# A change to a kernel

A Trainium2 kernel in raw Bass. Each change is traced through the code before it is run; then its result is given, and at the end why.

## The inputs

From the reference program:

~~~python
D_MODEL = 1024
BATCH = 1
SEQ = 512
DEPTH = 1
EPS = 1e-6
NEG_INF = -1e30
FORCE_SCORE = 1e4
N_BRANCH = 3
GMLP_WIDTH = 1024
GMLP_GROUPS = 4
GMLP_GROUP_DIM = GMLP_WIDTH // GMLP_GROUPS
GMLP_CHUNK = 128
NSA_HEADS = 16
NSA_KV_GROUPS = 4
NSA_HEAD_DIM = 64
NSA_HPG = NSA_HEADS // NSA_KV_GROUPS
NSA_Q_WIDTH = NSA_HEADS * NSA_HEAD_DIM
NSA_KV_WIDTH = NSA_KV_GROUPS * NSA_HEAD_DIM
CMP_BLOCK = 32
CMP_STRIDE = 16
CMP_HIDDEN = 256
SEL_BLOCK = 64
SEL_TOP_N = 16
WINDOW = 512
NSA_Q_CHUNK = 64
RNN_WIDTH = 1024
RNN_HEADS = 16
RNN_HEAD_DIM = RNN_WIDTH // RNN_HEADS
CONV_WIDTH = 4
LRU_C = 8.0
D_FF = -(-8 * D_MODEL // (3 * 256)) * 256
IN_SPLITS = (GMLP_WIDTH, GMLP_WIDTH, NSA_Q_WIDTH, 6 * NSA_KV_WIDTH, N_BRANCH * NSA_HEADS, RNN_WIDTH, RNN_WIDTH, N_BRANCH * D_MODEL)
D_IN = sum(IN_SPLITS)
DEPTH_2 = 2
HEAD_DIM = 64
N_HEADS_A = 8
N_HEADS_B = 8
N_KV_HEADS_B = 2
DILATED_BRANCHES = ((128, 1), (512, 4), (2048, 16))
WINDOW_B = 128
REL_BUCKETS = 32
RWKV_HEAD = 64
def setup_inputs(seed=0):
    out = dict(first_inputs(seed))
    for name, value in second_inputs(seed + 1).items():
        if name != "x":
            out[name + "_2"] = value
    return out
def setup_inputs(seed=0):
    import zlib
    import numpy as np
    out = dict(_drawn_inputs(seed))
    spreads = {}
    factors = {'gmlp_ln_b': 2.707,
     'nsa_pe_k': 8.0,
     'rnn_ba': 4.947,
     'rnn_bx': 3.595,
     'attn_sink_2': 8.0,
     'rk_gn_w_2': 2.744,
     'rk_gn_b_2': 6.57,
     'rk_w1_2': 6.127,
     'rk_w2_2': 5.954}
    for name, (base, spread) in spreads.items():
        noise = np.random.default_rng([zlib.crc32(name.encode()), seed]).standard_normal(out[name].shape)
        drawn = base * np.exp(spread * noise) if base else spread * noise
        out[name] = __import__('jax').numpy.asarray(drawn.astype(out[name].dtype))
    for name, factor in factors.items():
        out[name] = (out[name] * factor).astype(out[name].dtype)
    return out
~~~

## The kernel

This version passes the check below. Parts that the changes do not touch are left out, as marked.

~~~python
import math
from contextlib import ExitStack
import numpy as np
import concourse.bass as bass
from concourse import mybir
F32 = mybir.dt.float32
F32R = mybir.dt.float32r
ALU = mybir.AluOpType
ACT = mybir.ActivationFunctionType
AX = mybir.AxisListType
P = 128
S = 512
D = 1024
NB = D // P
QT = S // P
PIECE = 2048
ROOM = 53200
RING = 3
# ... lines 19 to 22 left out
NFF = DFF // P
MLP = 4096
NMLP = MLP // P
NH = 16
NCMP = 31
CH = 64
NCH = S // CH
LEVELS = (2, 4, 8, 16, 32)
DECAY = math.exp(-0.5)
# ... lines 32 to 47 left out
class Engine:
    def __init__(self, sem):
        self.sem, self.count, self.queue, self.met = sem, 0, [], {}
    def wait(self, *tokens):
        for t in tokens:
            if t is None:
                continue
            if isinstance(t, list):
                self.wait(*t)
            elif self.met.get(id(t[0]), 0) < t[1]:
                self.met[id(t[0])] = t[1]
                self.queue.append(lambda e, t=t: e.wait_ge(t[0], t[1]))
    def do(self, fn, *tokens):
        self.wait(*tokens)
        self.count += 1
        self.queue.append(lambda e: fn(e).then_inc(self.sem, 1))
        return (self.sem, self.count)
    def quiet(self, fn, *tokens):
        self.wait(*tokens)
        self.queue.append(fn)
    def dma(self, out, in_, sem, value, *tokens):
        self.wait(*tokens)
        self.queue.append(lambda e: e.dma_start(out, in_).then_inc(sem, 16))
        return (sem, value)
    def now(self):
        return (self.sem, self.count)
class Core:
    pass
def program(nc, I, out, dbg=None):
    stop = dbg["stop"] if dbg else None
    with ExitStack() as ctx:
        names = iter(range(10 ** 6))
        def semaphore(name):
            return ctx.enter_context(nc.semaphore(f"{name}{next(names)}"))
        psum = [ctx.enter_context(nc.psum_tensor(f"bank{i}", [P, 512], F32)) for i in range(8)]
        pe, act, dve, pool, sp = (Engine(semaphore(n)) for n in ("pe", "act", "dve", "pool", "sp"))
        top = [0]
        levels = []
        def region(level, size, *splits):
# ... lines 87 to 90 left out
            for n in splits:
                pairs.append([sub.enter_context(nc.sbuf_tensor(f"{part}{next(names)}", [P, n], F32R))
# ... lines 93 to 98 left out
            levels.append((sub, sub.enter_context(nc.sbuf_tensor(f"arena{next(names)}", [P, size], F32)), own + size, size))
            top[0] = 0
            return pairs
        def alloc(n):
            arena, size = levels[-1][1], levels[-1][3]
            a = arena[:, top[0]:top[0] + n]
            top[0] += n
            assert top[0] <= size, (top[0], size)
            return a
        def alloc3(a, b):
            return alloc(a * b).rearrange("p (a b) -> p a b", b=b)
        def barrier():
            tokens = [e.now() for e in (pe, act, dve, pool)]
            for e in (pe, act, dve, pool):
                e.wait(tokens)
        def load(pairs, *tokens):
            s = semaphore("ld")
            for dst, src in pairs:
                pool.dma(dst, src, s, 0, *tokens)
            return (s, 16 * len(pairs))
        region(0, RING * PIECE + NVEC + 5 * P + 4 + NB * S)
        ring_t = alloc(RING * PIECE)
        slots = [ring_t[:, i * PIECE:(i + 1) * PIECE] for i in range(RING)]
        slot_sem = [semaphore("w") for _ in range(RING)]
# ... lines 123 to 128 left out
        def issue(token):
# ... lines 130 to 133 left out
            sp.dma(slots[i % RING][:, 0:n], I[name][:, a:a + n], slot_sem[i % RING], 0, token)
# ... lines 135 to 153 left out
        for _ in range(RING):
            issue(None)
        bank_free = [None] * 8
        turn = [0]
        def bank():
            i = turn[0] % ROT
            turn[0] += 1
            return i, psum[i], bank_free[i]
        def mm(out_, lhsT, rhs, start, stop_, last, *tokens):
            if last:
                return pe.do(lambda e: e.matmul(out_, lhsT, rhs, start=start, stop=stop_, skip_group_check=True), *tokens)
            return pe.quiet(lambda e: e.matmul(out_, lhsT, rhs, start=start, stop=stop_, skip_group_check=True), *tokens)
        def tr(out_, in_, ident_, last, *tokens):
            if last:
                return pe.do(lambda e: e.transpose(out_, in_, ident_), *tokens)
            return pe.quiet(lambda e: e.transpose(out_, in_, ident_), *tokens)
# ... lines 170 to 196 left out
        def gemm_split(name, nblocks, kt, parts, rhs_token, evac, each=None):
            n = 0
            for nb in range(nblocks):
                i, ps, free = bank()
                for k in range(kt):
# ... lines 202 to 208 left out
                    last = k == kt - 1 or n % 8 == 7 or (each is not None and nb == nblocks - 1)
# ... lines 210 to 244 left out
        vec, at = {}, 0
# ... lines 246 to 248 left out
        ident = alloc(P)
        tri = alloc(P)
        ones = alloc(P)
        bd = alloc(P)
        bdm = alloc(P)
        eps = alloc(4)
        c_tok = load([(vec_t, I["vecs"][:, :]), (ident, I["ident"][:, :]), (tri, I["tri"][:, :]), (bd, I["bd"][:, :])])
# ... lines 256 to 259 left out
        xT = alloc3(NB, S)
        x_tok = load([(xT, I["xT"].rearrange("(k p) t -> p k t", p=P))])
        region(1, None)
        for e in (pe, act, dve, pool):
            e.wait(c_tok, k1, k2, k3, x_tok)
# ... lines 265 to 301 left out
        def copy(eng, dst, src, *tokens):
            if eng is act:
                return act.do(lambda e: e.activation(dst, src, ACT.Copy), *tokens)
            return eng.do(lambda e: e.tensor_copy(dst, src), *tokens)
        def turns(nb):
            return act if nb % 2 else dve
        def stopped(name, ap):
            if stop == name:
                barrier()
                shape = dbg["out"]
                s = semaphore("dbg")
                sp.dma(shape, ap, s, 16, [e.now() for e in (pe, act, dve, pool)])
                sp.wait((s, 16))
# ... lines 315 to 330 left out
        T.vec = vec
        T.I = I
        T.alloc = alloc
        T.alloc3 = alloc3
        T.bank = bank
        T.mm = mm
        T.tr = tr
# ... lines 338 to 341 left out
        T.ring_t = ring_t
        T.copy = copy
        T.psum = psum
        T.bank_free = bank_free
        T.xT = xT
        T.ident = ident
# ... lines 348 to 351 left out
        T.load = load
# ... lines 353 to 355 left out
        T.eps = eps
# ... lines 357 to 366 left out
        T.semaphore = semaphore
        T.bd = bd
        T.bdm = bdm
# ... lines 370 to 383 left out
        s = semaphore("out")
        sp.dma(out.rearrange("(k p) t -> p k t", p=P), xT, s, 16, t)
        sp.wait((s, 16))
        assert state["at"] == len(pieces)
        emit()
def layer1(g):
    pe, act, dve, pool, vec, I = g.pe, g.act, g.dve, g.pool, g.vec, g.I
    alloc, alloc3, bank, mm, tr, gemm, take, release = g.alloc, g.alloc3, g.bank, g.mm, g.tr, g.gemm, g.take, g.release
    copy, psum, bank_free, xT, ident, top = g.copy, g.psum, g.bank_free, g.xT, g.ident, g.top
# ... lines 393 to 415 left out
    v_tok = act.now()
# ... lines 417 to 431 left out
        i, ps, free = bank()
# ... lines 433 to 438 left out
        bank_free[i] = a
        dve.do(lambda e, fb=fb: e.tensor_tensor(yA[:, fb, :], yA[:, fb, :], uT[:, fb, :], ALU.mult), a)
# ... lines 441 to 460 left out
    def kv_evac(nb, ps, t):
        eng = act if nb % 2 else dve
        what, half = nb // 2, nb % 2
        for gi in range(2):
            grp = 2 * half + gi
            src = ps[64 * gi:64 * gi + 64, :]
            if what < 2:
                dst = (kc2, vc2)[what]
                t2 = copy(eng, dst[0:64, grp, :], src, t)
                t2 = copy(eng, dst[64:128, grp, 0:S - 1], src[:, 1:S], t)
            else:
                dst = (ks, kw)[what - 2]
                t2 = copy(eng, dst[0:64, 0, grp, :], src, t)
                t2 = copy(eng, dst[64:128, 1, grp, :], src, t)
# ... lines 475 to 479 left out
    i, ps, free = bank()
# ... lines 481 to 486 left out
    bank_free[i] = t = copy(dve, gT[0:48, :], ps[0:48, :], t)
    i, ps, free = bank()
    for qt in range(QT):
        t = tr(ps[:, qt * 48:qt * 48 + 48], gT[0:48, qt * P:(qt + 1) * P], ident[0:48, 0:48], qt == QT - 1, free, t)
    bank_free[i] = act.do(lambda e, ps=ps: e.activation(gat, ps[:, 0:192].rearrange("p (a b) -> p a b", b=48), ACT.Sigmoid), t)
# ... lines 492 to 498 left out
    w2 = alloc(4 * 64).rearrange("p (a b c) -> p a b c", a=2, b=2)
    w2_tok = g.load([(w2, I["w_cmp2"].rearrange("p (a b c) -> p a b c", a=2, b=2))])
    for kind in range(2):
        src = (kc2, vc2)[kind]
        for hb in range(2):
# ... lines 504 to 514 left out
            bank_free[i] = act.do(lambda e, ps=ps, c=c: e.activation(hid[:, c, 0:124], ps[:, 0:124], ACT.Gelu_apprx_tanh,
                                                                     bias=peb[:, c:c + 1]), a)
    h2 = act.now()
    i, ps, free = bank()
# ... lines 519 to 521 left out
    bank_free[i] = copy(dve, kc[64:128, :], ps[0:64, 0:124], t)
    i, ps, free = bank()
# ... lines 524 to 527 left out
    bank_free[i] = kc_tok = copy(dve, vcS[0:NCMP, :, :], ps[0:NCMP, 0:256].rearrange("p (a b) -> p a b", b=64), t)
# ... lines 529 to 563 left out
    def scores(h, br, buf):
# ... lines 565 to 572 left out
        for qt, n, i, ps, t, m in tiles:
            dve.do(lambda e, ps=ps, qt=qt: e.tensor_tensor(ps[:, qt * P:(qt + 1) * P], ps[:, qt * P:(qt + 1) * P],
                                                           g.tri, ALU.add), t)
            dve.wait(dve.now(), Pb_free[buf])
            maxima.append(dve.do(lambda e, ps=ps, n=n, m=m: e.tensor_reduce(m[:, 0:1], ps[:, 0:n], AX.X, ALU.max, negate=True)))
        done = []
        for (qt, n, i, ps, t, m), a in zip(tiles, maxima):
# ... lines 580 to 611 left out
        i, ps, free = bank()
# ... lines 613 to 616 left out
        bank_free[i] = c = copy(dve, PT[j][0:NCMP, :], ps[0:NCMP, :], t, PT_free[j])
# ... lines 618 to 620 left out
    o_free = [None, None]
    for n, (h, br) in enumerate(jobs):
# ... lines 623 to 628 left out
        last = values(h, br, n % 2, ready, o)
# ... lines 630 to 650 left out
    for dst, name in ((bda, "rnn_wa"), (bdx, "rnn_wx")):
# ... lines 652 to 687 left out
        for w, dst, bias in ((bda, rr, "rnn_ba"), (bdx, ii, "rnn_bx")):
# ... lines 689 to 724 left out
    x_tok = g.load([(xT, I["xT"].rearrange("(k p) t -> p k t", p=P))])
# ... lines 726 to 735 left out
    for c in range(3):
# ... lines 737 to 741 left out
        def add(n, ps, t):
# ... lines 743 to 760 left out
    pool.wait(x_tok)
    t = g.rstd_of(mo, r, act.now(), dve.now())
    x_tok = g.add_normed(mo, vec["g_post_mix"], r, t)
# ... lines 764 to 767 left out
    half = NFF // 2
# ... lines 769 to 771 left out
    sg = [alloc(S) for _ in range(2)]
# ... lines 773 to 779 left out
        free = pe.now()
# ... lines 781 to 800 left out
def mlp(g, layer):
    act, dve, pe = g.act, g.dve, g.pe
    half = NMLP // 2
# ... lines 804 to 815 left out
        free = pe.now()
# ... lines 817 to 827 left out
def attention2(g):
    pe, act, dve, pool, vec, I = g.pe, g.act, g.dve, g.pool, g.vec, g.I
    alloc, alloc3, bank, mm, tr, gemm, take, release = g.alloc, g.alloc3, g.bank, g.mm, g.tr, g.gemm, g.take, g.release
    copy, psum, bank_free, xT, ident, top = g.copy, g.psum, g.bank_free, g.xT, g.ident, g.top
# ... lines 832 to 837 left out
        pool.do(lambda e, q=q: e.memset(q[0:64, 1], 0.0))
        pool.do(lambda e, q=q: e.memset(q[64:128, 0], 0.0))
# ... lines 840 to 849 left out
    for half in range(2):
        i, ps, free = bank()
        t = mm(ps[0:16, :], tab[0:32, :], oh[0:32, half * 512:half * 512 + 512], True, True, True, free, ld)
        bank_free[i] = b_tok = copy(dve, bv[0:16, half * 512:half * 512 + 512], ps[0:16, :], t)
    s_b = g.semaphore("bv")
# ... lines 855 to 859 left out
    def evac(nb, ps, t):
# ... lines 861 to 867 left out
        for gi in range(2):
            for c in range(2):
                t2 = copy(eng, kb[64 * c:64 * c + 64, c, gi, :], ps[64 * gi:64 * gi + 64, :], t)
# ... lines 871 to 873 left out
    i, ps, free = bank()
# ... lines 875 to 879 left out
    bank_free[i] = copy(dve, VB, ps[:, :].rearrange("p (a b) -> p a b", b=P), t)
    ws = [take("w_va", 512) for _ in range(NB)]
    for qt in range(QT):
        i, ps, free = bank()
        for k in range(NB):
            t = mm(ps[:, :], hT[:, k, qt * P:(qt + 1) * P], ws[k][0], k == 0, k == NB - 1, k == NB - 1, free, ws[k][1])
        bank_free[i] = copy(g.turns(qt), VA[:, qt, :], ps[:, :], t)
# ... lines 887 to 891 left out
    bt_sem = [g.semaphore("bt") for _ in range(2)]
# ... lines 893 to 902 left out
    def bias(h):
# ... lines 904 to 906 left out
        pool.dma(b, src, bt_sem[h % 2], 0, BT_free[h % 2], bv_tok)
        return pool.do(lambda e: e.tensor_tensor(b, b, mA if h < 8 else mB, ALU.add), (bt_sem[h % 2], 16 * (h // 2 + 1)), mk)
    bias_tok = [None] * 18
    bias_tok[0] = bias(0)
    def scores(h, buf):
# ... lines 912 to 914 left out
        for qt in range(QT):
            a0, a1 = keys(h, qt)
# ... lines 917 to 919 left out
        for qt, n, off, i, ps, t, pb in tiles:
            bank_free[i] = a = dve.do(lambda e, ps=ps, n=n, off=off, pb=pb: e.tensor_tensor(
                pb, ps[:, 0:n], BT[h % 2][:, 896 - off - n:896 - off][:, ::-1], ALU.add), t, bias_tok[h], Pb_free[buf])
            a = dve.do(lambda e, pb=pb, qt=qt: e.tensor_reduce(m[:, 0, qt:qt + 1], pb, AX.X, ALU.max), a)
        BT_free[h % 2] = a
        if h >= 8:
            a = dve.do(lambda e: e.tensor_tensor(m[:, 0, :], m[:, 0, :], sink[:, h - 8:h - 7].broadcast_to((P, QT)), ALU.max), a, ld)
        a = dve.do(lambda e: e.tensor_scalar(m[:, 1, :], m[:, 0, :], -1.0, None, ALU.mult), a)
        for qt, n, off, i, ps, t, pb in tiles:
            b = act.do(lambda e, pb=pb, qt=qt: e.activation(pb, pb, ACT.Exp, bias=m[:, 1, qt:qt + 1], accum_out=m[:, 2, qt:qt + 1]), a)
        if h >= 8:
            b = act.do(lambda e: e.activation(m[:, 3, :], m[:, 1, :], ACT.Exp, bias=sink[:, h - 8:h - 7]), a)
        return b
    def weights(h, buf, b):
        m = nm[:, buf, :].rearrange("p (c q) -> p c q", q=QT)
        if h >= 8:
            b = dve.do(lambda e: e.tensor_tensor(m[:, 2, :], m[:, 2, :], m[:, 3, :], ALU.add), b)
        a = dve.do(lambda e: e.reciprocal(m[:, 4, :], m[:, 2, :]), b)
        out = []
        for qt in range(QT):
            pb = Pb[buf][:, qt, slice(*keys(h, qt))]
            out.append(dve.do(lambda e, pb=pb, qt=qt: e.tensor_scalar(pb, pb, m[:, 4, qt:qt + 1], None, ALU.mult), a))
        return out
    def values(h, buf, tok, o, free_o):
        b0 = 64 * (h % 2)
        tiles = []
        for kt in range(QT):
            qs = [qt for qt in range(QT) if keys(h, qt)[0] <= kt * P < keys(h, qt)[1]]
            a0, a1 = qs[0] * P, (qs[-1] + 1) * P
            i, ps, free = bank()
            for qt in qs:
                t = tr(ps[:, qt * P:(qt + 1) * P], Pb[buf][:, qt, kt * P:(kt + 1) * P], ident, qt == qs[-1], free, tok)
            j = n_pt[0] % NPT
            n_pt[0] += 1
            bank_free[i] = c = copy(act, PT[j][:, a0:a1], ps[:, a0:a1], t, PT_free[j])
            tiles.append((kt, j, a0, a1, c))
        Pb_free[buf] = t
        for kt, j, a0, a1, c in tiles:
            V = VA[:, kt, h * 64:h * 64 + 64] if h < 8 else VB[:, kt, (h - 8) // 4 * 64:(h - 8) // 4 * 64 + 64]
            PT_free[j] = last = mm(o[b0:b0 + 64, a0:a1], V, PT[j][:, a0:a1], kt == 0, kt == QT - 1, True, c,
                                   free_o if kt == 0 else None)
        return last
    ready = weights(0, 0, scores(0, 0))
    o_free = [None, None]
    for h in range(NH):
        if h + 1 < NH:
            bias_tok[h + 1] = bias(h + 1)
            nxt = scores(h + 1, (h + 1) % 2)
        o = psum[6 + (h // 2) % 2]
        last = values(h, h % 2, ready, o, o_free[(h // 2) % 2] if h % 2 == 0 else None)
        if h % 2 == 1:
            o_free[(h // 2) % 2] = o_tok = copy(act, oT[:, h // 2, :], o[:, :], last)
# ... lines 972 to 978 left out
    u, r = alloc3(NB, S), alloc(S)
    g.splitting(slots, "w_ao")
    o_tok = [g.split(oT[:, k, :], *(p[:, k * S:(k + 1) * S] for p in os_)) for k in range(NB)]
    g.gemm_split("w_ao", NB, NB, lambda k: [p[:, k * S:(k + 1) * S] for p in os_], lambda k: o_tok[k],
                 lambda nb, ps, t: copy(g.turns(nb), u[:, nb, :], ps[:, :], t))
    t = g.rstd_of(u, r, act.now(), dve.now())
    g.add_normed(u, vec["norm_g"][:, 8:16], r, t)
    if g.stopped("x3", xT):
# ... lines 987 to 990 left out
    if g.stopped("x4", xT):
        g.state["stopped"] = True
        return
    g.barrier()
def rwkv(g):
    g.region(1, 3 * NB * S + 6 * S)
    pe, act, dve, pool, vec, I = g.pe, g.act, g.dve, g.pool, g.vec, g.I
    alloc, alloc3, bank, mm, tr, gemm = g.alloc, g.alloc3, g.bank, g.mm, g.tr, g.gemm
    copy, psum, bank_free, xT, ident, top = g.copy, g.psum, g.bank_free, g.xT, g.ident, g.top
    top[0] = g.base
    rT, kT, vT = alloc3(NB, S), alloc3(NB, S), alloc3(NB, S)
    tw, ta, tg = alloc3(2, S), alloc3(2, S), alloc3(2, S)
# ... lines 1003 to 1008 stand in the diff
    raw = [alloc(S) for _ in range(2)]
    raw_free = [None, None]
    mp, mn = vec["mu_prev"], vec["mu_next"]
    g.splitting(slots, "w_rw", "w_ra", "w_rg1", "w_rr", "w_rk", "w_rv")
    z_tok = pool.do(lambda e: e.memset(hT[:, :, 0:1], 0.0), pool.now())
    z_tok = pool.do(lambda e: e.memset(hT[:, :, S + 1:S + 2], 0.0), z_tok)
    a = dve.do(lambda e: e.tensor_tensor(own, mp, mn, ALU.add))
    own_tok = dve.do(lambda e: e.tensor_scalar(own, own, -1.0, 1.0, ALU.mult, ALU.add), a)
    t = g.rstd_of(xT, r)
    h_tok = g.normed(xT, vec["norm_g"][:, 32:40], hT[:, :, 1:S + 1], r, t)
    used = [None] * NB
    def mixed(c):
        out = []
        for k in range(NB):
            m, q = 8 * c + k, raw[k % 2]
            a = act.do(lambda e, k=k, m=m, q=q: e.activation(q, hT[:, k, 1:S + 1], ACT.Copy, scale=own[:, m:m + 1]),
                       h_tok, z_tok, own_tok, raw_free[k % 2])
            a = dve.do(lambda e, k=k, m=m, q=q: e.scalar_tensor_tensor(q, hT[:, k, 0:S], mp[:, m:m + 1], q, ALU.mult, ALU.add), a)
            a = dve.do(lambda e, k=k, m=m, q=q: e.scalar_tensor_tensor(q, hT[:, k, 2:S + 2], mn[:, m:m + 1], q, ALU.mult, ALU.add), a)
            raw_free[k % 2] = t = g.split(q, *(p[:, k * S:(k + 1) * S] for p in mix), a, used[k])
            out.append(t)
        return out
    def halves(dst, ps, f, t):
        act.do(lambda e: e.activation(dst[0:64, 0, :], ps[0:64, :], f), t)
        return act.do(lambda e: e.activation(dst[64:128, 1, :], ps[64:128, :], f), t)
    for c, name, nblocks, evac in (
            (1, "w_rw", 1, lambda nb, ps, t: halves(tw, ps, ACT.Tanh, t)),
            (4, "w_ra", 1, lambda nb, ps, t: halves(ta, ps, ACT.Copy, t)),
            (5, "w_rg1", 2, lambda nb, ps, t: act.do(lambda e: e.activation(tg[:, nb, :], ps[:, :], ACT.Sigmoid), t)),
            (0, "w_rr", NB, lambda nb, ps, t: copy(act, rT[:, nb, :], ps[:, :], t)),
            (2, "w_rk", NB, lambda nb, ps, t: copy(act, kT[:, nb, :], ps[:, :], t)),
            (3, "w_rv", NB, lambda nb, ps, t: copy(act, vT[:, nb, :], ps[:, :], t))):
        m_tok = mixed(c)
        used = [None] * NB
        g.gemm_split(name, nblocks, NB, lambda k: [p[:, k * S:(k + 1) * S] for p in mix], lambda k: m_tok[k], evac, used)
    g.barrier()
    g.region(2, None)
# ... lines 1046 to 1086 stand in the diff
    def norm_rows(b):
        a = dve.do(lambda e: e.tensor_scalar(kk, kT[:, b, :], vec["k_k"][:, b:b + 1], None, ALU.mult))
        s = act.do(lambda e: e.activation(t1, kk, ACT.Square), a)
        i, ps, free = bank()
        t = mm(ps[:, :], g.bd, t1, True, True, True, free, s)
        bank_free[i] = s = act.do(lambda e, ps=ps: e.activation(t2, ps[:, :], ACT.Sqrt), t)
# ... lines 1093 to 1162 stand in the diff
                half = slice(64 * hh, 64 * hh + 64)
                m_tok = dve.do(lambda e, half=half, prod=prod, hh=hh, cs2=cs2: e.tensor_tensor(
                    LT[half, cs2, half], prod[0:64, :, 0, hh, :], strict[0:64].unsqueeze(1).broadcast_to((64, 2, CH)), ALU.mult), t)
            mk_tok = dve.do(lambda e, prod=prod, cs2=cs2: e.tensor_tensor(
                MK[64:128, cs2, :].rearrange("p c (h t) -> p c h t", h=2), prod[64:128, :, 0, :, :],
                strict[64:128].unsqueeze(1).unsqueeze(1).broadcast_to((64, 2, 2, CH)), ALU.mult), t)
            bank_free[i] = dve.do(lambda e, prod=prod, cs2=cs2: e.tensor_tensor(
                o.MR[:, cs2, :].rearrange("p c (h t) -> p c h t", h=2), prod[:, :, 1, :, :],
                upto.unsqueeze(1).unsqueeze(1).broadcast_to((P, 2, 2, CH)), ALU.mult), t)
            yield
# ... lines 1173 to 1190 stand in the diff
            for q in range(2):
                i, ps, free = bank()
                for c in range(4):
                    t = tr(ps[:, c * P:(c + 1) * P], XT[:, 4 * q + c, :], ident, c == 3, free, xts[q])
                bank_free[i] = c_tok = copy(act, X[:, 4 * q:4 * q + 4, :], ps[:, :].rearrange("p (a b) -> p a b", b=P), t, y_used)
                xs.append(c_tok)
                yield
            for q in range(2):
                i, ps, free = bank()
# ... lines 1200 to 1213 stand in the diff
                yield
        for q in range(2):
            i, ps, free = bank()
            for c in range(4):
# ... lines 1218 to 1250 stand in the diff
            u_free = t = mm(ps[:, 0:P], o.XT[:, ch, :], U, True, True, True, free, a)
            sv = copy(dve, o.SAV[0:64, ch, 0:64], ps[0:64, 0:64], t)
            bank_free[i] = sv = copy(dve, o.SAV[0:64, ch, 64:128], ps[64:128, 64:128], t)
            yield
            i, ps, free = bank()
            for hh in range(2):
                h0 = 64 * hh
# ... lines 1258 to 1264 stand in the diff
            sb = []
            for hh in range(2):
                h0 = 64 * hh
                blk = Sb[h0:h0 + 64, h0:h0 + 64]
                if first:
# ... lines 1270 to 1281 stand in the diff
        yield
        bank_free[i] = a = dve.do(lambda e, ps=ps: e.tensor_tensor(oS, oS, ps[:, :], ALU.subtract), t)
        s = act.do(lambda e: e.activation(q1, oS, ACT.Square), a)
        yield
        i, ps, free = bank()
        t = mm(ps[:, :], g.bdm, q1, True, True, True, free, s)
        yield
        bank_free[i] = s = act.do(lambda e, ps=ps: e.activation(q2, ps[:, :], ACT.Sqrt, bias=g.eps[:, 1:2]), t)
        yield
        a = dve.do(lambda e: e.reciprocal(q2, q2), s)
# ... lines 1292 to 1298 stand in the diff
        if d == 0:
            bank_free[i] = a = dve.do(lambda e, ps=ps: e.tensor_tensor(ysum, oS, ps[:, :], ALU.mult), a, t)
# ... lines 1301 to 1316 stand in the diff
    g.barrier()
    if g.stopped("y6", yT):
# ... lines 1319 to 1330 stand in the diff
        return
    g.barrier()
    mlp(g, 1)
def _fm(w):
    k, n = w.shape
    return np.ascontiguousarray(w.reshape(k // P, P, n // P, P).transpose(1, 2, 0, 3).reshape(P, -1))
def _tm(w):
    k, n = w.shape
    return np.ascontiguousarray(w.reshape(k // P, P, n // 512, 512).transpose(1, 2, 0, 3).reshape(P, -1))
def _vec(v):
    return v.reshape(-1, P).T
def _bucket(rel):
# ... lines 1343 to 1346 left out
def _constants():
    c = {}
    f = np.float32
    c["ident"] = np.eye(P, dtype=f)
    i = np.arange(P)
    c["tri"] = np.where(i[None, :] <= i[:, None], 0.0, NEG).astype(f)
    c["bd"] = np.kron(np.eye(2), np.ones((64, 64))).astype(f)
    pos = np.arange(S).reshape(QT, P).T[:, :, None]
    end = np.arange(NCMP)[None, None, :] * 16 + 31
    c["cneg"] = np.where(end <= pos, 0.0, NEG).astype(f).reshape(P, -1)
# ... lines 1357 to 1364 left out
    s, t = np.arange(CH)[:, None], np.arange(CH)[None, :]
# ... lines 1366 to 1371 left out
    c["starts"] = (np.arange(S) % CH > 0).astype(f).reshape(1, -1)
    return c
def _layout(x):
    a = {n: np.asarray(v) for n, v in x.items()}
    o = _constants()
    o["xT"] = np.ascontiguousarray(a["x"][0].T)
# ... lines 1378 to 1389 left out
    for c in range(3):
        parts = [_fm(mg[:, c * D:(c + 1) * D]).reshape(P, NB, 1024), _fm(br[c]).reshape(P, NB, 1024)]
# ... lines 1392 to 1394 left out
    fi = _fm(np.stack([fi[:, :DFF].reshape(D, NFF, P), fi[:, DFF:].reshape(D, NFF, P)], 2).reshape(D, -1))
# ... lines 1396 to 1403 left out
    for layer in range(2):
        for j in range(2):
            half = slice(j * MLP // 2, (j + 1) * MLP // 2)
            o[f"w_m1{layer}{j}"] = _fm(a["mlp_w1_2"][layer][:, half])
            o[f"w_m2{layer}{j}"] = _fm(a["mlp_w2_2"][layer][half])
# ... lines 1409 to 1415 left out
    o["rk2"] = np.ascontiguousarray(np.concatenate(
        [a["rk_w2_2"][0].reshape(P, D), a["rk_a2_2"][0].reshape(P, D), a["rk_g2_2"][0, 0], a["rk_g2_2"][0, 1]], 1))
# ... lines 1418 to 1420 left out
    o["rnn_wa"], o["rnn_wx"] = a["rnn_wa"][0], a["rnn_wx"][0]
    src = {"g_pre_mix": "g_pre_mix", "g_post_mix": "g_post_mix", "g_pre_ffn": "g_pre_ffn", "g_post_ffn": "g_post_ffn",
           "conv_w": "rnn_conv_w", "conv_b": "rnn_conv_b", "rnn_ba": "rnn_ba", "rnn_bx": "rnn_bx",
           "rnn_lam": "rnn_lam", "pe_k": "nsa_pe_k", "pe_v": "nsa_pe_v", "norm_g": "norm_g_2",
           "mu_prev": "rk_mu_prev_2", "mu_next": "rk_mu_next_2", "k_k": "rk_k_k_2", "k_a": "rk_k_a_2",
           "r_k": "rk_r_k_2", "gn_w": "rk_gn_w_2", "gn_b": "rk_gn_b_2", "w0": "rk_w0_2", "a0": "rk_a0_2"}
    o["vecs"] = np.ascontiguousarray(np.concatenate([_vec(a[src[n]]) for n, _ in VECS], 1))
    return o
def kernel(**inputs):
    import concourse.bacc as bacc
    from concourse.bass_utils import run_bass_kernel_spmd
    nc = bacc.Bacc("TRN2", target_bir_lowering=False, num_devices=1)
# ... lines 1433 to 1438 stand in the diff
    r = run_bass_kernel_spmd(nc, [{f"in_{n}": a for n, a in arrays.items()}], core_ids=[0])
    return np.ascontiguousarray(r.results[0]["out_0"].T)[None]
~~~

## The check

Each version is built for the chip and then run in the instruction-level simulator with its race detector on. The run must end, and the outputs must be finite and agree with the reference within bounds. A version can fail by a data race, a semaphore race, a deadlock, NaN or inf, wrong values, a read of memory that it has not written, or a refusal by the build. The simulator fills memory that was never written with NaN and refuses most reads of bytes that still belong to an earlier tile. The race detector takes semaphore waits and drains, with what follows from them, as order. Queue order serves between TensorE's matmuls and transposes, except in the row-tile case below; on another engine it does not order a compute instruction's write after an earlier compute instruction's read, whatever the distance. It also counts as data races, when nothing orders them, two engines on one PSUM bank and 32-partition quadrant, reads included; two matmuls from different row tiles of one tiling mode into one bank and quadrant; and two Pool instructions in which different Q7 cores both read or both write the same 16 partitions, the cores being counted from each operand's start partition. A wait on an engine's compute instruction covers its earlier compute instructions. Most reads of SBUF or PSUM bytes last written under another tensor's name are refused, padding included.

## Change 1, to the kernel above

~~~diff
--- before.py
+++ after.py
@@ -1003,6 +1003,8 @@
     for q in (tw, ta):
         pool.do(lambda e, q=q: e.memset(q[0:64, 1, :], 0.0))
         pool.do(lambda e, q=q: e.memset(q[64:128, 0, :], 0.0))
+    x_sem = g.semaphore("kept")
+    x_tok = pool.dma(I["kept_x"].rearrange("(k p) t -> p k t", p=P), xT, x_sem, 16)
     slots, mix = g.region(2, None, 3 * 1024, NB * S)
     hT = alloc3(NB, S + 2)
     r, own = alloc(S), alloc(48)
@@ -1046,41 +1048,38 @@
     lm = alloc(2 * 6 * P).rearrange("p (d l a) -> p d l a", d=2, l=6)
     mM = alloc3(2, P)
     rm = alloc(S)
-    w2s = [alloc(4 * P).rearrange("p (a b) -> p a b", a=4) for _ in range(2)]
-    omka, nw0, na0 = alloc(NB), alloc(16), alloc(16)
+    w2s = [alloc(4 * P).rearrange("p (a b) -> p a b", a=4) for _ in range(3)]
+    omka = alloc(NB)
     ld = g.load([(lm, I["levels"].rearrange("p (d l a) -> p d l a", d=2, l=6)),
                  (mM, I["maskM"].rearrange("p (a b) -> p a b", b=P)), (rm, I["starts"][0, :].partition_broadcast(P))])
     kk, sg, cs, aa, kd, e1, e2, t1, t2 = (alloc(S) for _ in range(9))
     BK, BKs = (alloc(2 * S).rearrange("p (c a t) -> p c a t", a=2, t=CH) for _ in range(2))
-    LM = BK.rearrange("p c a t -> p c (a t)")
-    Y = BKs.rearrange("p c a t -> p c (a t)")
-    X = alloc3(NCH, P)
-    LT, MK = alloc3(NCH, P), alloc3(NCH, P)
+    LM, Y, X, LT, MK = (alloc3(NCH, P) for _ in range(5))
+    lent = [g.ring_t[:, j * 1024:(j + 1) * 1024].rearrange("p (c t) -> p c t", t=P) for j in range(6)]
+    lent += [xT[:, 2 * j:2 * j + 2, :].rearrange("p a b -> p (a b)").rearrange("p (c t) -> p c t", t=P) for j in range(4)]
+    A = [q.rearrange("p c (h t) -> p c h t", h=2) for q in lent[0:3]]
+    R = lent[3].rearrange("p c (h t) -> p c h t", h=2)
+    rhos, wcs, bons = [alloc(S) for _ in range(3)], [alloc(NCH) for _ in range(3)], [alloc(S) for _ in range(4)]
     sets = []
     for j in range(2):
         b = Core()
-        b.AR = g.ring_t[:, j * 2048:(j + 1) * 2048].rearrange("p (c a h t) -> p c a h t", a=2, h=2, t=CH)
-        b.G1 = g.ring_t[:, 4096 + j * 1024:4096 + (j + 1) * 1024].rearrange("p (c t) -> p c t", t=P)
-        b.MR, b.XT, b.BKn, b.SAV = alloc3(NCH, P), alloc3(NCH, P), alloc3(NCH, P), alloc3(NCH, P)
-        b.rho = alloc(S)
-        b.bon, b.wc = alloc(S), alloc(NCH)
-        b.done = None
+        b.G1, b.MR, b.XT = lent[4 + j], lent[6 + j], lent[8 + j]
+        b.BKn, b.SAV = alloc3(NCH, P), alloc3(NCH, P)
         sets.append(b)
     U, Sb = alloc(P), alloc(P)
     oS, q1, q2, ysum = alloc(S), alloc(S), alloc(S), alloc(S)
     vec_k = vec["k_a"]
+    for q in (pe, act, dve, pool):
+        q.wait(x_tok)
     for q in [Sb, LT, MK, g.ring_t]:
         pool.do(lambda e, q=q: e.memset(q, 0.0))
     for b in sets:
         pool.do(lambda e, b=b: e.memset(b.SAV[0:64], 0.0))
-    dve.do(lambda e: e.tensor_scalar(nw0, vec["w0"], -1.0, None, ALU.mult))
-    dve.do(lambda e: e.tensor_scalar(na0, vec["a0"], -1.0, None, ALU.mult))
     dve.do(lambda e: e.tensor_scalar(omka, vec_k, -1.0, 1.0, ALU.mult, ALU.add))
-    w2_sem = [g.semaphore("w2") for _ in range(2)]
+    w2_sem = [g.semaphore("w2") for _ in range(3)]
     g.barrier()
     for e in (pe, act, dve, pool):
         e.wait(ld)
-    prep_done = [None] * 16
     engines = (pe, act, dve, pool)
     def chunks(ap):
         return ap.rearrange("p (c t) -> p c t", t=CH)
@@ -1093,70 +1092,80 @@
         a = dve.do(lambda e: e.tensor_scalar(t2, t2, 1e-12, None, ALU.max), s)
         a = dve.do(lambda e: e.reciprocal(t2, t2), a)
         return dve.do(lambda e: e.tensor_tensor(kk, kk, t2, ALU.mult), a)
-    def sigmoid(dst, ps, bias, t):
-        s = act.do(lambda e: e.activation(dst, ps[:, :], ACT.Exp, scale=-1.0, bias=bias), t)
-        a = dve.do(lambda e: e.tensor_scalar(dst, dst, 1.0, None, ALU.add), s)
-        return s, dve.do(lambda e: e.reciprocal(dst, dst), a)
-    def prepare(n):
+    done = {}
+    def begin(*stages):
+        for e in engines:
+            e.wait(*(done.get(q) for q in stages))
+    def end(stage):
+        done[stage] = [e.now() for e in engines]
+    def w2_of(b):
+        return w2s[b % 3]
+    kept = {"w2": None, "kk": None}
+    def head(n):
         b, d = n // 2, n % 2
-        o = sets[n % 2]
-        free_set = o.done
-        w2 = w2s[b % 2]
-        if n:
-            for e in engines:
-                e.wait(prep_done[n - 1])
+        begin(("head", n - 1), ("advance", n - 3), ("tail", n - 4))
+        rho, wc = rhos[n % 3], wcs[n % 3]
+        w2 = w2_of(b)
         if d == 0:
-            prepare.w2_tok = pool.dma(w2, I["rk2"].rearrange("p (a n) -> p a n", a=4)[:, :, b * P:(b + 1) * P],
-                                      w2_sem[b % 2], 16 * (b // 2 + 1), sets[1].done if b >= 2 else None)
-            prepare.kk_tok = norm_rows(b)
-        kk_tok, w2_tok = prepare.kk_tok, prepare.w2_tok
+            kept["w2"] = pool.dma(w2, I["rk2"].rearrange("p (a n) -> p a n", a=4)[:, :, b * P:(b + 1) * P],
+                                  w2_sem[b % 3], 16 * (b // 3 + 1))
+            kept["kk"] = norm_rows(b)
+        kk_tok, w2_tok = kept["kk"], kept["w2"]
         yield
         i, ps, free = bank()
         t = mm(ps[:, :], w2[:, 0, :], tw[:, d, :], True, True, True, free, w2_tok)
-        bank_free[i], s1 = sigmoid(sg, ps, nw0[:, 8 * d + b:8 * d + b + 1], t)
-        yield
+        bank_free[i] = s1 = act.do(lambda e, ps=ps: e.activation(sg, ps[:, :], ACT.Sigmoid, bias=vec["w0"][:, 8 * d + b:8 * d + b + 1]), t)
         i, ps, free = bank()
         t = mm(ps[:, :], w2[:, 1, :], ta[:, d, :], True, True, True, free)
-        bank_free[i], s2 = sigmoid(aa, ps, na0[:, 8 * d + b:8 * d + b + 1], t)
+        bank_free[i] = s2 = act.do(lambda e, ps=ps: e.activation(aa, ps[:, :], ACT.Sigmoid, bias=vec["a0"][:, 8 * d + b:8 * d + b + 1]), t)
         yield
         st = -1 if d else 1
         a = dve.do(lambda e: e.tensor_tensor_scan(cs[:, ::st], rm, sg[:, ::st], 0.0, ALU.mult, ALU.add), s1)
         last = chunks(cs)[:, :, 0:1] if d else chunks(cs)[:, :, CH - 1:CH]
         s3 = act.do(lambda e: e.activation(e1, cs, ACT.Exp, scale=-DECAY), a)
         s4 = act.do(lambda e: e.activation(e2, cs, ACT.Exp, scale=DECAY), a)
-        s5 = act.do(lambda e: e.activation(o.wc.unsqueeze(2), last, ACT.Exp, scale=-DECAY), a, free_set)
+        s5 = act.do(lambda e: e.activation(wc.unsqueeze(2), last, ACT.Exp, scale=-DECAY), a)
         a = dve.do(lambda e: e.tensor_tensor(sg, cs, sg, ALU.subtract), a)
         s6 = act.do(lambda e: e.activation(sg, sg, ACT.Exp, scale=-DECAY), a)
         yield
-        for q in range(2):
-            i, ps, free = bank()
-            for c in range(4):
-                ch = 4 * q + c
-                t = tr(ps[0:CH, c * P:(c + 1) * P], vT[:, b, ch * CH:(ch + 1) * CH], ident, c == 3, free)
-            bank_free[i] = v_tok = copy(act, o.SAV[64:128, 4 * q:4 * q + 4, :], ps[0:CH, :].rearrange("p (a b) -> p a b", b=P), t)
-            yield
         a = dve.do(lambda e: e.tensor_scalar(kd, aa, vec_k[:, b:b + 1], omka[:, b:b + 1], ALU.mult, ALU.add), s2)
         kd_tok = dve.do(lambda e: e.tensor_tensor(kd, kd, kT[:, b, :], ALU.mult), a)
-        a = pool.do(lambda e: e.tensor_tensor(o.rho, rT[:, b, :], e1, ALU.mult), s3)
-        ar = []
+        yield
+        rho_tok = pool.do(lambda e: e.tensor_tensor(rho, rT[:, b, :], e1, ALU.mult), s3)
         for hh in range(2):
             half = slice(64 * hh, 64 * hh + 64)
-            ar.append(act.do(lambda e, half=half, hh=hh: e.activation(o.AR[half, :, 1, hh, :], chunks(o.rho)[half], ACT.Copy), a))
-            ar.append(dve.do(lambda e, half=half, hh=hh: e.scalar_tensor_tensor(
-                o.AR[half, :, 0, hh, :], chunks(kk)[half], -1.0, chunks(sg)[half], ALU.mult, ALU.mult), s6, kk_tok))
-        a = pool.do(lambda e: e.tensor_tensor(t1, kk, aa, ALU.mult), s2, kk_tok)
-        a = dve.do(lambda e: e.tensor_tensor(BK[:, :, 0, :], chunks(t1), chunks(e2), ALU.mult), a, s4)
+            dve.do(lambda e, half=half, hh=hh: e.scalar_tensor_tensor(
+                A[n % 3][half, :, hh, :], chunks(kk)[half], -1.0, chunks(sg)[half], ALU.mult, ALU.mult), s6, kk_tok)
+        yield
+        bk_in = pool.do(lambda e: e.tensor_tensor(t1, kk, aa, ALU.mult), s2, kk_tok)
+        read = done.get(("products", n - 1))
+        assert n == 0 or read
+        for hh in range(2):
+            half = slice(64 * hh, 64 * hh + 64)
+            act.do(lambda e, half=half, hh=hh: e.activation(R[half, :, hh, :], chunks(rho)[half], ACT.Copy), rho_tok, read)
+        yield
+        a = dve.do(lambda e: e.tensor_tensor(BK[:, :, 0, :], chunks(t1), chunks(e2), ALU.mult), bk_in, s4, read)
         bk = dve.do(lambda e: e.tensor_tensor(BK[:, :, 1, :], chunks(kd), chunks(e2), ALU.mult), kd_tok)
-        bks = pool.do(lambda e: e.tensor_tensor(BKs.rearrange("p c a t -> p c (a t)"), BK.rearrange("p c a t -> p c (a t)"),
-                                                o.wc.unsqueeze(2).broadcast_to((P, NCH, P)), ALU.mult), bk, s5)
         yield
+        pool.do(lambda e: e.tensor_tensor(BKs.rearrange("p c a t -> p c (a t)"), BK.rearrange("p c a t -> p c (a t)"),
+                                          wc.unsqueeze(2).broadcast_to((P, NCH, P)), ALU.mult), bk, s5, read)
+        c = dve.do(lambda e: e.scalar_tensor_tensor(t2, rT[:, b, :], vec["r_k"][:, b:b + 1], kd, ALU.mult, ALU.mult))
+        yield
+        i, ps, free = bank()
+        t = mm(ps[:, :], g.bd, t2, True, True, True, free, c)
+        bank_free[i] = dve.do(lambda e, ps=ps: e.tensor_tensor(bons[n % 4], vT[:, b, :], ps[:, :], ALU.mult), t)
+        end(("head", n))
+    def middle(n):
+        b, d = n // 2, n % 2
+        o = sets[n % 2]
+        begin(("head", n), ("middle", n - 1), ("advance", n - 2))
         strict, upto = mM[:, d, 0:CH], mM[:, d, CH:P]
         for q in range(4):
             i, ps, free = bank()
             for c in range(2):
-                t = mm(ps[:, c * 256:(c + 1) * 256], BK[:, 2 * q + c, :, :], o.AR[:, 2 * q + c, :, :, :], True, True,
-                       c == 1, free, bk, ar)
-            p1 = t
+                ch = 2 * q + c
+                mm(ps[:, c * 256:c * 256 + 128], BK[:, ch, :, :], A[n % 3][:, ch, :, :], True, True, False, free)
+                t = mm(ps[:, c * 256 + 128:c * 256 + 256], BK[:, ch, :, :], R[:, ch, :, :], True, True, c == 1)
             prod = ps[:, :].rearrange("p (c k h t) -> p c k h t", c=2, k=2, h=2)
             cs2 = slice(2 * q, 2 * q + 2)
             for hh in range(2):
@@ -1173,18 +1182,25 @@
         for q in range(2):
             i, ps, free = bank()
             for c in range(4):
-                t = tr(ps[:, c * P:(c + 1) * P], BKs[:, 4 * q + c, :, :], ident, c == 3, free, bks)
-            bkt = t
+                t = tr(ps[:, c * P:(c + 1) * P], BKs[:, 4 * q + c, :, :], ident, c == 3, free)
             bank_free[i] = copy(act, o.BKn[:, 4 * q:4 * q + 4, :], ps[:, :].rearrange("p (a b) -> p a b", b=P), t)
+            yield
+        done[("products", n)] = t
+        for q in range(2):
+            i, ps, free = bank()
+            for c in range(4):
+                ch = 4 * q + c
+                t = tr(ps[0:CH, c * P:(c + 1) * P], vT[:, b, ch * CH:(ch + 1) * CH], ident, c == 3, free)
+            bank_free[i] = v_tok = copy(act, o.SAV[64:128, 4 * q:4 * q + 4, :], ps[0:CH, :].rearrange("p (a b) -> p a b", b=P), t)
             yield
         XT = o.XT
         def masked(level, *tokens):
             return pool.do(lambda e: e.tensor_tensor(LM, LT, lm[:, d, level, :].unsqueeze(1).broadcast_to((P, NCH, P)),
                                                      ALU.mult), m_tok, *tokens)
-        a = masked(0, p1, bks)
+        a = masked(0)
         a = pool.do(lambda e: e.tensor_tensor(XT, LM, ident.unsqueeze(1).broadcast_to((P, NCH, P)), ALU.add), a)
         xts = [a, a]
-        y_used = a
+        y_used = y_read = a
         for level in range(1, 6):
             lt = masked(level, y_used)
             xs, ys = [], []
@@ -1200,14 +1216,14 @@
                 for c in range(4):
                     t = mm(ps[:, c * P:(c + 1) * P], LM[:, 4 * q + c, :], X[:, 4 * q + c, :], True, True, c == 3, free, lt, xs[q])
                 y_used = t
-                bank_free[i] = c_tok = copy(act, Y[:, 4 * q:4 * q + 4, :], ps[:, :].rearrange("p (a b) -> p a b", b=P), t, bkt)
+                bank_free[i] = c_tok = copy(act, Y[:, 4 * q:4 * q + 4, :], ps[:, :].rearrange("p (a b) -> p a b", b=P), t, y_read)
                 ys.append(c_tok)
                 yield
             for q in range(2):
                 i, ps, free = bank()
                 for c in range(4):
                     t = mm(ps[:, c * P:(c + 1) * P], Y[:, 4 * q + c, :], XT[:, 4 * q + c, :], True, True, c == 3, free, ys[q])
-                bkt = t
+                y_read = t
                 bank_free[i] = xts[q] = dve.do(lambda e, ps=ps, q=q: e.tensor_tensor(
                     XT[:, 4 * q:4 * q + 4, :], XT[:, 4 * q:4 * q + 4, :],
                     ps[:, :].rearrange("p (a b) -> p a b", b=P), ALU.add), t, xts[q])
@@ -1218,33 +1234,28 @@
                 for hh in range(2):
                     h0 = 64 * hh
                     t = mm(ps[h0:h0 + 64, c * P + h0:c * P + h0 + 64], MK[:, 4 * q + c, h0:h0 + 64], o.SAV[:, 4 * q + c, h0:h0 + 64],
-                           True, True, c == 3 and hh == 1, free, v_tok, mk_tok, free_set)
+                           True, True, c == 3 and hh == 1, free, v_tok, mk_tok)
             for hh in range(2):
                 half = slice(64 * hh, 64 * hh + 64)
                 bank_free[i] = copy(act, o.G1[half, 4 * q:4 * q + 4, half],
                                     ps[half, :].rearrange("p (a b) -> p a b", b=P)[:, :, half], t)
             yield
-        c = dve.do(lambda e: e.scalar_tensor_tensor(t1, rT[:, b, :], vec["r_k"][:, b:b + 1], kd, ALU.mult, ALU.mult))
-        i, ps, free = bank()
-        t = mm(ps[:, :], g.bd, t1, True, True, True, free, c)
-        bank_free[i] = dve.do(lambda e, ps=ps: e.tensor_tensor(o.bon, vT[:, b, :], ps[:, :], ALU.mult), t)
-        prep_done[n] = [e.now() for e in engines]
+        end(("middle", n))
     def advance(n):
         b, d = n // 2, n % 2
         o = sets[n % 2]
-        w2 = w2s[b % 2]
-        for e in engines:
-            e.wait(prep_done[n])
+        rho, wc = rhos[n % 3], wcs[n % 3]
+        begin(("middle", n), ("head", n), ("tail", n - 2), ("advance", n - 1))
         O = psum[6 + n % 2]
         o_free = bank_free[6 + n % 2]
-        sb = u_free = sets[1 - n % 2].done
+        sb = u_free = None
         first = True
         for ch in (range(NCH - 1, -1, -1) if d else range(NCH)):
             if first:
                 a = dve.do(lambda e, ch=ch: e.tensor_copy(U, o.G1[:, ch, :]), u_free)
             else:
                 i, ps, free = bank()
-                t = mm(ps[:, 0:P], o.AR[:, ch, 0, :, :], Sb, True, True, True, free, sb)
+                t = mm(ps[:, 0:P], A[n % 3][:, ch, :, :], Sb, True, True, True, free, sb)
                 bank_free[i] = a = dve.do(lambda e, ps=ps, ch=ch: e.tensor_tensor(U, ps[:, 0:P], o.G1[:, ch, :], ALU.add), t, u_free)
             yield
             i, ps, free = bank()
@@ -1258,7 +1269,7 @@
                 t = mm(ps[h0:h0 + 64, 0:64], o.BKn[:, ch, h0:h0 + 64], o.SAV[:, ch, h0:h0 + 64], True, True, hh == 1, free, sv)
             o_cols = slice(ch * CH, (ch + 1) * CH)
             if not first:
-                mm(O[:, o_cols], Sb, o.rho[:, o_cols], True, False, False, o_free)
+                mm(O[:, o_cols], Sb, rho[:, o_cols], True, False, False, o_free)
             for hh in range(2):
                 h0 = 64 * hh
                 o_last = mm(O[h0:h0 + 64, o_cols], o.SAV[:, ch, h0:h0 + 64], o.MR[:, ch, h0:h0 + 64], first, True, hh == 1, o_free)
@@ -1270,12 +1281,17 @@
                     a = dve.do(lambda e, ps=ps, h0=h0, blk=blk: e.tensor_copy(blk, ps[h0:h0 + 64, 0:64]), t, u_free)
                 else:
                     a = dve.do(lambda e, ps=ps, h0=h0, blk=blk, ch=ch: e.scalar_tensor_tensor(
-                        blk, blk, o.wc[h0:h0 + 64, ch:ch + 1], ps[h0:h0 + 64, 0:64], ALU.mult, ALU.add), t, o_last)
+                        blk, blk, wc[h0:h0 + 64, ch:ch + 1], ps[h0:h0 + 64, 0:64], ALU.mult, ALU.add), t, o_last)
                 sb.append(a)
             bank_free[i] = a
             first = False
             yield
-        a = copy(dve, oS, O[:, :], o_last)
+        end(("advance", n))
+    def tail(n):
+        b, d = n // 2, n % 2
+        O, w2 = psum[6 + n % 2], w2_of(b)
+        begin(("advance", n), ("tail", n - 1), ("head", n))
+        a = copy(dve, oS, O[:, :])
         bank_free[6 + n % 2] = a
         i, ps, free = bank()
         t = mm(ps[:, :], g.bdm, oS, True, True, True, free, a)
@@ -1292,7 +1308,7 @@
         a = dve.do(lambda e: e.tensor_tensor(oS, oS, q2, ALU.mult), a)
         a = dve.do(lambda e: e.tensor_scalar(oS, oS, vec["gn_w"][:, b:b + 1], vec["gn_b"][:, b:b + 1], ALU.mult, ALU.add), a)
         yield
-        a = pool.do(lambda e: e.tensor_tensor(oS, oS, o.bon, ALU.add), a)
+        a = pool.do(lambda e: e.tensor_tensor(oS, oS, bons[n % 4], ALU.add), a)
         i, ps, free = bank()
         t = mm(ps[:, :], w2[:, 2 + d, :], tg[:, d, :], True, True, True, free)
         yield
@@ -1301,16 +1317,18 @@
         else:
             bank_free[i] = a = dve.do(lambda e, ps=ps: e.tensor_tensor(oS, oS, ps[:, :], ALU.mult), a, t)
             a = pool.do(lambda e: e.tensor_tensor(rT[:, b, :], ysum, oS, ALU.add), a)
-        o.done = [e.now() for e in engines]
-    for _ in prepare(0):
-        pass
-    for n in range(16):
-        ahead = prepare(n + 1) if n < 15 else iter(())
-        for k, _ in enumerate(advance(n)):
-            for _ in range(2 if k % 2 else 1):
-                next(ahead, None)
-        for _ in ahead:
-            pass
+        end(("tail", n))
+    stages = ((advance, 0, 24), (middle, 1, 41), (head, 2, 9), (tail, -1, 9))
+    for n in range(-2, 17):
+        running = [[stage(n + ahead), 0, steps] for stage, ahead, steps in stages if 0 <= n + ahead < 16]
+        for k in range(24):
+            for q in running:
+                while q[1] * 24 < (k + 1) * q[2]:
+                    next(q[0], None)
+                    q[1] += 1
+        for q in running:
+            for _ in q[0]:
+                pass
     yT = rT
     g.barrier()
     g.resume()
@@ -1319,12 +1337,14 @@
         g.state["stopped"] = True
         return
     slots, ys = g.region(2, None, 3 * 1024, NB * S)
+    x_tok = g.load([(xT, I["kept_x"].rearrange("(k p) t -> p k t", p=P))])
     u, r = kT, alloc(S)
     g.splitting(slots, "w_ro")
     y_tok = [g.split(yT[:, k, :], *(p[:, k * S:(k + 1) * S] for p in ys)) for k in range(NB)]
     g.gemm_split("w_ro", NB, NB, lambda k: [p[:, k * S:(k + 1) * S] for p in ys], lambda k: y_tok[k],
                  lambda nb, ps, t: copy(g.turns(nb), u[:, nb, :], ps[:, :], t))
     t = g.rstd_of(u, r, act.now(), dve.now())
+    pool.wait(x_tok)
     g.add_normed(u, vec["norm_g"][:, 40:48], r, t)
     if g.stopped("x5", xT):
         g.state["stopped"] = True
@@ -1433,6 +1453,7 @@
     arrays = _layout(inputs)
     I = {n: nc.dram_tensor(f"in_{n}", a.shape, mybir.dt.from_np(a.dtype), kind="ExternalInput").ap()
          for n, a in arrays.items()}
+    I["kept_x"] = nc.dram_tensor("kept_x", (D, S), F32, kind="Internal").ap()
     I["scratch"] = nc.dram_tensor("scratch", (16, 1024), F32, kind="Internal").ap()
     out = nc.dram_tensor("out_0", (D, S), F32, kind="ExternalOutput").ap()
     program(nc, I, out)
~~~

### Trace

1. Hunks in order.
   - rwkv start: `pool.dma(I["kept_x"]..., xT, x_sem, 16)` saves xT to DRAM.
   - Allocation: three `w2s`; LM and Y lose their alias on BK/BKs; A (3), R and G1 (2) in `ring_t`; MR and XT in xT; three `rhos`/`wcs`, four `bons`.
   - `prepare` splits into `head` and `middle`; sigmoids move to ACT; `done` holds tokens per stage.
   - `advance` loses its end, which becomes `tail`.
   - Driver: `((advance, 0, 24), (middle, 1, 41), (head, 2, 9), (tail, -1, 9))` over n = -2..16.
   - After the loop: xT reloaded, `pool.wait(x_tok)`. `kernel`: Internal tensor `kept_x`.

2. Saving xT. Can the DMA read an unfinished xT? attention2 ends with `g.barrier()`, and Pool waits there on all four engines. The first new writers of xT bytes are Pool and DVE in `middle`, after `for q in (pe, act, dve, pool): q.wait(x_tok)`. The Trainium skill's DMA page says that only the full 16 on the semaphore means all data landed, and 16 is waited for. The reload follows the barrier after the loop, on Pool, which already met x_tok. `add_normed` is not printed; layer1 guards it with the same Pool wait. Nothing printed contradicts it.

3. Space, in fp32 columns.
   - Old changed part: 1024 + 40 + 2048 + 3072 + 2·5128 = 16440.
   - New: 1536 + 8 + 2048 + 5120 + 1536 + 24 + 2048 + 4096 = 16416.
   - It shrinks. `lent[0:6]` covers 6·1024 = 6144 = RING·PIECE, and `lent[6:10]` covers 4·1024 = NB·S.

4. Zeros. A, R and G1 are written only on diagonal halves. The memset of `g.ring_t` clears the rest, and `g.barrier()` follows. MR is written whole by DVE, XT whole by Pool. No unwritten read here.

5. Stage tokens. Iteration n runs advance(n), middle(n+1), head(n+2), tail(n-1). Does `done.get` ever return None for a needed stage? head(n+2) wants head(n+1), advance(n-1), tail(n-2), all ended in iteration n-1. middle(n+1) wants head(n+1), middle(n), advance(n-1); tail(n-1) wants advance(n-1), tail(n-2), head(n-1). All ended in time.

6. `assert n == 0 or read`. middle sets `products` in its 7th next: ceil(4·41/24) = 7, at k = 3. head reads it in its 6th next: 14·9/24 = 5.25, at k = 13. The assertion holds. `read` is the last BKs transpose on PE, and it covers the earlier reads of BK and R.

7. Rotating buffers. A, rho and wc (n%3) were last read by advance(n-3), and bons (n%4) by tail(n-4); both are in `begin`. w2s[b%3] is overwritten at head(2b), after tail(2b-4), past tail(2b-5), the last reader. t2: DVE's read in norm_rows precedes DVE's write `c`, and the A writes wait on `kk_tok` in between. Closed.

8. PSUM banks: does any stage yield between `bank()` and its `bank_free[i] =`? `bank()` returns the old token, so a bank taken again in that gap carries a stale one.
   - head: bank, mm, evacuation, no yield between.
   - middle: products, transposes, X, Y, XT and G1 all set `bank_free[i]` before their yield.
   - advance: all three banks per chunk are closed before each yield.
   - tail: `t = mm(ps[:, :], g.bdm, oS, ...)`, then `yield`, then `bank_free[i] = a = dve.do(... oS, oS, ps ... subtract), t)`. The gap is open. The mm on q1 and the mm on w2 have the same gap.

9. How many `bank()` calls fall in tail's first gap? tail's next count is ceil((k+1)·9/24): next 1 at k = 0, next 2 at k = 2. tail is last in each k. Take n = 1 (advance(1), middle(2), head(3), tail(0)). After tail's first bank at k = 0:
   - k = 1: advance's 2nd step takes call 1. middle goes from 2 to ceil(82/24) = 4 nexts, products q = 2 and 3: calls 2, 3.
   - k = 2: advance's 3rd step, call 4. middle goes to ceil(123/24) = 6 nexts, the two BKs transposes: calls 5, 6. head's 2nd next takes the sg and aa banks: calls 7, 8.
   - Then tail's subtract is issued.

10. Does ROT matter? Its line is left out. O occupies psum[6] and psum[7], so six fits, and call 6 takes tail's bank. There are only 8 banks, so at any ROT up to 8 one of the eight calls returns it. The gap k = 5 to k = 8 has three advance banks and middle nexts 12 to 16: eight again. The old driver made at most two `prepare` steps per yield, far fewer calls.

11. Is the clash ordered by something else? With six banks, call 6 is middle(2)'s transposes of `BKs[:, 4 + c]`. They wait on `free`, the token from before tail's mm. The subtract is queued on DVE only afterwards, so PE cannot wait on it. In the other direction, the subtract waits on tail's own mm. DVE's latest PE wait before that is advance's `sb` update at k = 2, whose mm precedes these transposes. The BKn copy runs on ACT, and head's step 2 evacuates on ACT, so DVE gains no later PE token. The PE write and DVE read of one bank, all quadrants, are unordered. ACT's BKn copy of that bank is likewise unordered against the DVE read; the skill's PSUM page says reads against reads on one bank and quadrant collide too.

12. Remaining places. O: advance(n) begins after tail(n-2), whose `copy(dve, oS, O[:, :])` freed it. rT: tail's write waits on head(n), and head(2b+1) is the last reader of that block. Y and X: `y_read` and `y_used` cover the reuse. Products: two start=True matmuls in one bank, disjoint columns, no accumulation. These close.

13. Weighing. The only open place is tail's bank held across a yield, and it occurs at every n from 1 where the other stages run. Overwritten means in `tail` would also give wrong values, but the unordered PE write, ACT read and DVE read on one bank come first under the race detector. The forecast is a data race at the first tail, in iteration n = 1.

Verdict before the run: it fails with a data race (chance of passing: 4 in 100).

### Result

The version failed with a data race.

~~~text
PsumBankConflict: PSUM bank conflict (core 0): DVE READ(bank3) and the earlier PE WRITE(bank3) both use PSUM bank 3, partitions 0-31, and nothing orders them: the earlier instruction is PE instruction #8727 and engine DVE is only synchronized with PE instructions through #8717.
Prior Instruction I-15612 :  PE Matmult out=[dt.float32@bank3_set+384:[[512, 128], [1, 128]]] in=[dt.float32@arena5_set+6504:[[11244, 128], [1, 128]], dt.float32@arena77_set+10376:[[26596, 128], [1, 128]]] start_tensor_calc=True stop_tensor_calc=True is_transpose=True tile_size=(128, 128) tile_position=(0, 0)  update:S[pe0]++1
Current Instruction I-25692 : DVE TensorTensor out=[dt.float32@arena77_set+23584:[[26596, 128], [1, 512]]] in=[dt.float32@arena77_set+23584:[[26596, 128], [1, 512]], dt.float32@bank3_set:[[512, 128], [1, 512]]] op=AluOpType.subtract  update:S[dve2]++1
~~~

## Why change 1 failed

Another version passed the same check. Against the failing version:

~~~diff
--- before.py
+++ after.py
@@ -1292,31 +1292,28 @@
         O, w2 = psum[6 + n % 2], w2_of(b)
         begin(("advance", n), ("tail", n - 1), ("head", n))
         a = copy(dve, oS, O[:, :])
-        bank_free[6 + n % 2] = a
-        i, ps, free = bank()
-        t = mm(ps[:, :], g.bdm, oS, True, True, True, free, a)
+        t = mm(O[:, :], g.bdm, oS, True, True, True, a)
         yield
-        bank_free[i] = a = dve.do(lambda e, ps=ps: e.tensor_tensor(oS, oS, ps[:, :], ALU.subtract), t)
+        a = dve.do(lambda e: e.tensor_tensor(oS, oS, O[:, :], ALU.subtract), t)
         s = act.do(lambda e: e.activation(q1, oS, ACT.Square), a)
         yield
-        i, ps, free = bank()
-        t = mm(ps[:, :], g.bdm, q1, True, True, True, free, s)
+        t = mm(O[:, :], g.bdm, q1, True, True, True, s)
         yield
-        bank_free[i] = s = act.do(lambda e, ps=ps: e.activation(q2, ps[:, :], ACT.Sqrt, bias=g.eps[:, 1:2]), t)
+        s = act.do(lambda e: e.activation(q2, O[:, :], ACT.Sqrt, bias=g.eps[:, 1:2]), t)
         yield
-        a = dve.do(lambda e: e.reciprocal(q2, q2), s)
-        a = dve.do(lambda e: e.tensor_tensor(oS, oS, q2, ALU.mult), a)
+        r = dve.do(lambda e: e.reciprocal(q2, q2), s)
+        yield
+        a = dve.do(lambda e: e.tensor_tensor(oS, oS, q2, ALU.mult), r)
         a = dve.do(lambda e: e.tensor_scalar(oS, oS, vec["gn_w"][:, b:b + 1], vec["gn_b"][:, b:b + 1], ALU.mult, ALU.add), a)
+        t = mm(O[:, :], w2[:, 2 + d, :], tg[:, d, :], True, True, True, s)
         yield
         a = pool.do(lambda e: e.tensor_tensor(oS, oS, bons[n % 4], ALU.add), a)
-        i, ps, free = bank()
-        t = mm(ps[:, :], w2[:, 2 + d, :], tg[:, d, :], True, True, True, free)
         yield
         if d == 0:
-            bank_free[i] = a = dve.do(lambda e, ps=ps: e.tensor_tensor(ysum, oS, ps[:, :], ALU.mult), a, t)
+            dve.do(lambda e: e.tensor_tensor(ysum, oS, O[:, :], ALU.mult), a, t)
         else:
-            bank_free[i] = a = dve.do(lambda e, ps=ps: e.tensor_tensor(oS, oS, ps[:, :], ALU.mult), a, t)
-            a = pool.do(lambda e: e.tensor_tensor(rT[:, b, :], ysum, oS, ALU.add), a)
+            a = dve.do(lambda e: e.tensor_tensor(oS, oS, O[:, :], ALU.mult), a, t)
+            pool.do(lambda e: e.tensor_tensor(rT[:, b, :], ysum, oS, ALU.add), a)
         end(("tail", n))
     stages = ((advance, 0, 24), (middle, 1, 41), (head, 2, 9), (tail, -1, 9))
     for n in range(-2, 17):
~~~

`tail` takes a rotating bank, issues `t = mm(ps[:, :], g.bdm, oS, True, True, True, free, a)`, then reaches `yield` before `bank_free[i] = a = dve.do(`. Until it resumes, `bank()` hands out that bank with an old token.

Six calls later, `middle` takes it for the second `BKs` transposes. The message's operand fits: BKs starts at column 9480 of that arena, and 9480 + 7·128 = 10376, chunk 7. Output column 384 is c = 3, and 23584 is `oS`. So the sixth call returning the same bank fits ROT = 6.

The counts fit too. DVE last met PE at `advance`'s state product (#8717, likely). Two output matmuls and eight transposes then reach #8727. The subtract waits only for `tail`'s own, older matmul, so nothing orders it with the transpose.

The rule comes from the code (a token must be stored before the bank can be taken again) and from the check's bank rule.

The repair drops every `bank()` from `tail` and uses `O`, psum[6] or psum[7]. `advance(n)` returns there only after `("tail", n - 2)`. That cures it.

A chip could be harmed: the Trainium skill's PSUM page gives `PSUM_COLLISION`, status 1004, for an overlapping TensorE write and VectorE read. Without overlap, a late subtract would read transposed data. Not run.

The trace in hindsight. The forecast was right, by the real cause. Steps 8 to 11 decided it: the open gap, the eight calls counted by hand, the sixth being the `BKs[:, 4 + c]` transposes, and DVE's latest PE wait being the `sb` update. Recounted: `middle` stands at 2, 4 and 6 nexts for k = 0, 1, 2, and `head` at 1, 1, 2.

No step's conclusion is false. Step 12 miscounts: the products put two start=True matmuls per chunk and two chunks in one bank, so four, on disjoint columns all the same.

Step 10 rested on the left-out ROT; the message fits six, and the verdict held for any ROT up to 8. Step 13's iteration n = 1 is not settled, since the message prints no n. Step 11's second pair, ACT's BKn copy against the DVE read, is likely but not reported; the passing version has neither it nor the other two gaps of step 8.

To carry over. When generators are re-interleaved, find each `yield` between taking a rotating bank and storing its release token, and count how many banks the other stages take in that gap against the rotation length. The old driver ran at most two `prepare` steps per `advance` yield; the new one allows eight calls in `tail`'s first gap.
